# Moving PSUM bank clears for the decode value sums from TensorE to ScalarE, and pairing the squares ahead of the first RMS mean

A Trainium2 kernel in raw Bass, reviewed for correctness before it was run.

## The reference

~~~python
import jax, jax.numpy as jnp
from jax import lax
import numpy as np
D_MODEL = 1024
BATCH = 1
SEQ = 512
DEPTH = 1
DEC_BATCH = 8
DEC_SEQ = 1
PAST_LEN = 4096
PAGE_SIZE = 128
SB_HEADS = 8
SB_HEAD_DIM = 64
SB_WIDTH = SB_HEADS * SB_HEAD_DIM
SB_BLOCK = 128
SB_BIAS_HI = -2.0
SB_BIAS_LO = -10.0
GLA_HEADS = 4
GLA_DK = 64
GLA_DV = 128
GLA_KW = GLA_HEADS * GLA_DK
GLA_VW = GLA_HEADS * GLA_DV
GLA_GATE_RANK = 16
GLA_GATE_TAU = 16.0
GLA_CHUNK = 64
PEER_HEADS = 8
PEER_N_KEYS = 128
PEER_N_EXPERTS = PEER_N_KEYS * PEER_N_KEYS
PEER_TOPK = 16
PEER_QDIM = 256
PEER_HALF = PEER_QDIM // 2
PEER_BLOCK = 256
PLE_DIM = 256
RMS_EPS = 1e-6
_IN_SIZES = (SB_WIDTH, SB_WIDTH, SB_WIDTH,
             GLA_KW, GLA_KW, GLA_VW, GLA_VW,
             GLA_GATE_RANK,
             D_MODEL, D_MODEL)
IN_COLS = sum(_IN_SIZES)
_IN_SPLITS = tuple(int(s) for s in np.cumsum(_IN_SIZES)[:-1])
kernel_name = 'hybrid_stickbreak_gla_peer_step'
def rmsnorm(x, g):
    xf = x.astype(jnp.float32)
    y = xf * lax.rsqrt(jnp.mean(xf * xf, axis=-1, keepdims=True) + RMS_EPS)
    return (y * g.astype(jnp.float32)).astype(x.dtype)
def sb_attend(q, k_segs, v_segs, q_off, k_pos, bias):
    b, tq, h, d = q.shape
    qb = min(SB_BLOCK, tq)
    nq = -(-tq // qb)
    qp = jnp.pad(q, ((0, 0), (0, nq * qb - tq), (0, 0), (0, 0)))
    q_blocks = qp.reshape(b, nq, qb, h, d).transpose(1, 0, 2, 3, 4)
    pos_blocks = (q_off + jnp.arange(nq * qb)).reshape(nq, qb)
    split_pts = [int(s) for s in np.cumsum([kk.shape[1] for kk in k_segs])[:-1]]
    scale = d ** -0.5
    bias_f = bias.astype(jnp.float32)[None, :, None, None]
    def one_block(args):
        qblk, pblk = args
        z = jnp.concatenate([jnp.einsum('bqhd,bkhd->bhqk', qblk, kk) for kk in k_segs],
                            axis=-1).astype(jnp.float32) * scale + bias_f
        mask = k_pos[None, :] < pblk[:, None]
        log_beta = jax.nn.log_sigmoid(z)
        log_keep = jnp.where(mask, jax.nn.log_sigmoid(-z), 0.0)
        later = lax.cumsum(log_keep, axis=3, reverse=True) - log_keep
        w = jnp.where(mask, jnp.exp(log_beta + later), 0.0).astype(qblk.dtype)
        ws = jnp.split(w, split_pts, axis=-1)
        return sum(jnp.einsum('bhqk,bkhd->bqhd', wi, vi) for wi, vi in zip(ws, v_segs))
    out = lax.map(one_block, (q_blocks, pos_blocks))
    return out.transpose(1, 0, 2, 3, 4).reshape(b, nq * qb, h, d)[:, :tq]
def gla_scan(q, k, v, log_a, s0):
    b, t, h, dk = q.shape
    dv = v.shape[-1]
    c = min(GLA_CHUNK, t)
    n = -(-t // c)
    pad = ((0, 0), (0, n * c - t), (0, 0), (0, 0))
    def blocks(a):
        a = jnp.pad(a.astype(jnp.float32), pad)
        return a.reshape(b, n, c, h, a.shape[-1]).transpose(1, 0, 3, 2, 4)
    causal = jnp.tril(jnp.ones((c, c), dtype=bool))
    def step(s, inp):
        qc, kc, vc, ac = inp
        cum = jnp.cumsum(ac, axis=2)
        o = jnp.einsum('bhtd,bhde->bhte', qc * jnp.exp(cum), s)
        diff = jnp.where(causal[:, :, None], cum[:, :, :, None, :] - cum[:, :, None, :, :], -jnp.inf)
        scores = jnp.einsum('bhtd,bhtsd,bhsd->bhts', qc, jnp.exp(diff), kc)
        o = o + jnp.einsum('bhts,bhse->bhte', scores, vc)
        last = cum[:, :, -1:, :]
        s = jnp.exp(last[:, :, 0, :])[..., None] * s + jnp.einsum('bhsd,bhse->bhde', kc * jnp.exp(last - cum), vc)
        return s, o
    s_fin, o = lax.scan(step, s0.astype(jnp.float32), (blocks(q), blocks(k), blocks(v), blocks(log_a)))
    o = o.transpose(1, 0, 3, 2, 4).reshape(b, n * c, h, dv)[:, :t]
    return o.astype(v.dtype), s_fin
def peer(x, w_q, sub_keys, expert_u, expert_v):
    t, d = x.shape
    blk = min(PEER_BLOCK, t)
    nb = -(-t // blk)
    xb = jnp.pad(x, ((0, nb * blk - t), (0, 0))).reshape(nb, blk, d)
    def one_block(xc):
        q = (xc @ w_q).reshape(blk, PEER_HEADS, 2, PEER_HALF)
        s = jnp.einsum('thcd,hcnd->thcn', q, sub_keys).astype(jnp.float32)
        s1, i1 = lax.top_k(s[:, :, 0], PEER_TOPK)
        s2, i2 = lax.top_k(s[:, :, 1], PEER_TOPK)
        cand = (s1[..., :, None] + s2[..., None, :]).reshape(blk, PEER_HEADS, PEER_TOPK * PEER_TOPK)
        top_s, top_c = lax.top_k(cand, PEER_TOPK)
        e = (jnp.take_along_axis(i1, top_c // PEER_TOPK, axis=-1) * PEER_N_KEYS
             + jnp.take_along_axis(i2, top_c % PEER_TOPK, axis=-1))
        g = jax.nn.softmax(top_s, axis=-1)
        act = jax.nn.gelu(jnp.einsum('td,thkd->thk', xc, expert_u[e]).astype(jnp.float32), approximate=False)
        return jnp.einsum('thk,thkd->td', (g * act).astype(xc.dtype), expert_v[e])
    y = lax.map(one_block, xb)
    return y.reshape(nb * blk, d)[:t]
def trunk_layer(h, p, q_off, past_k, past_v, s0, norm1_g, w_in, b_gate, qa_norm_g, ka_norm_g, sb_bias,
                w_alpha, b_alpha, ob_norm_g, w_up_a, w_up_b, w_o, norm2_g, w_peer_q, peer_sub_keys,
                expert_u, expert_v, norm3_g, w_ple, w_ple_gate):
    bsz, t, _ = h.shape
    xn = rmsnorm(h, norm1_g)
    z = xn @ w_in
    qa, ka, va, qb, kb, vb, rb, ab, gza, gzb = jnp.split(z, _IN_SPLITS, axis=-1)
    qa = rmsnorm(qa.reshape(bsz, t, SB_HEADS, SB_HEAD_DIM), qa_norm_g)
    ka = rmsnorm(ka.reshape(bsz, t, SB_HEADS, SB_HEAD_DIM), ka_norm_g)
    va = va.reshape(bsz, t, SB_HEADS, SB_HEAD_DIM)
    new_pos = q_off + jnp.arange(t)
    if past_k is None:
        k_segs, v_segs, k_pos = (ka,), (va,), new_pos
    else:
        k_segs, v_segs = (past_k, ka), (past_v, va)
        k_pos = jnp.concatenate([jnp.arange(past_k.shape[1]), new_pos])
    ya = sb_attend(qa, k_segs, v_segs, q_off, k_pos, sb_bias).reshape(bsz, t, SB_WIDTH)
    qb = qb.reshape(bsz, t, GLA_HEADS, GLA_DK) * (GLA_DK ** -0.5)
    kb = kb.reshape(bsz, t, GLA_HEADS, GLA_DK)
    vb = vb.reshape(bsz, t, GLA_HEADS, GLA_DV)
    log_a = (jax.nn.log_sigmoid((ab @ w_alpha + b_alpha).astype(jnp.float32)) / GLA_GATE_TAU
             ).reshape(bsz, t, GLA_HEADS, GLA_DK)
    ob, s_new = gla_scan(qb, kb, vb, log_a, s0)
    yb = rmsnorm(ob, ob_norm_g).reshape(bsz, t, GLA_VW) * jax.nn.silu(rb)
    ga = jax.nn.sigmoid(gza + b_gate[0])
    gb = jax.nn.sigmoid(gzb + b_gate[1])
    h = h + (ga * (ya @ w_up_a) + gb * (yb @ w_up_b)) @ w_o
    h = h + peer(rmsnorm(h, norm2_g).reshape(bsz * t, D_MODEL), w_peer_q, peer_sub_keys,
                 expert_u, expert_v).reshape(bsz, t, D_MODEL)
    h = h + (p @ w_ple) * jax.nn.sigmoid(rmsnorm(h, norm3_g) @ w_ple_gate)
    return h, ka, va, s_new
def setup_inputs(seed: int = 0) -> dict:
    key = jax.random.key(seed)
    ks = jax.random.split(key, 32)
    f = jnp.float32
    n_pages = PAST_LEN // PAGE_SIZE
    n_used = DEC_BATCH * n_pages
    n_pool = n_used + n_used // 4
    def nrm(k, shape, scale):
        return jax.random.normal(k, shape, f) * scale
    def gain(k, shape):
        return 1.0 + 0.02 * jax.random.normal(k, shape, f)
    page_table = jax.random.permutation(ks[7], n_pool)[:n_used].reshape(DEC_BATCH, n_pages).astype(jnp.int32)
    sb_bias = (jnp.linspace(SB_BIAS_HI, SB_BIAS_LO, SB_HEADS, dtype=f)[None, :]
               + nrm(ks[27], (DEPTH, SB_HEADS), 0.1))
    return {
        'x_prompt': nrm(ks[0], (BATCH, SEQ, D_MODEL), 1.0),
        'x_sample': nrm(ks[1], (DEC_BATCH, DEC_SEQ, D_MODEL), 1.0),
        'p_prompt': nrm(ks[2], (DEPTH, BATCH, SEQ, PLE_DIM), 1.0),
        'p_sample': nrm(ks[3], (DEPTH, DEC_BATCH, DEC_SEQ, PLE_DIM), 1.0),
        'cache_k': nrm(ks[4], (DEPTH, n_pool, PAGE_SIZE, SB_HEADS, SB_HEAD_DIM), 1.0),
        'cache_v': nrm(ks[5], (DEPTH, n_pool, PAGE_SIZE, SB_HEADS, SB_HEAD_DIM), 1.0),
        'state_gla': nrm(ks[6], (DEPTH, DEC_BATCH, GLA_HEADS, GLA_DK, GLA_DV), 0.3),
        'page_table': page_table,
        'norm1_g': gain(ks[8], (DEPTH, D_MODEL)),
        'w_in': nrm(ks[9], (DEPTH, D_MODEL, IN_COLS), D_MODEL ** -0.5),
        'b_gate': nrm(ks[10], (DEPTH, 2, D_MODEL), 0.1),
        'qa_norm_g': gain(ks[11], (DEPTH, SB_HEAD_DIM)),
        'ka_norm_g': gain(ks[12], (DEPTH, SB_HEAD_DIM)),
        'sb_bias': sb_bias,
        'w_alpha': nrm(ks[13], (DEPTH, GLA_GATE_RANK, GLA_KW), GLA_GATE_RANK ** -0.5),
        'b_alpha': nrm(ks[14], (DEPTH, GLA_KW), 0.1),
        'ob_norm_g': gain(ks[15], (DEPTH, GLA_DV)),
        'w_up_a': nrm(ks[16], (DEPTH, SB_WIDTH, D_MODEL), SB_WIDTH ** -0.5),
        'w_up_b': nrm(ks[17], (DEPTH, GLA_VW, D_MODEL), GLA_VW ** -0.5),
        'w_o': nrm(ks[18], (DEPTH, D_MODEL, D_MODEL), D_MODEL ** -0.5),
        'norm2_g': gain(ks[19], (DEPTH, D_MODEL)),
        'w_peer_q': nrm(ks[20], (DEPTH, D_MODEL, PEER_HEADS * PEER_QDIM), D_MODEL ** -0.5),
        'peer_sub_keys': nrm(ks[21], (DEPTH, PEER_HEADS, 2, PEER_N_KEYS, PEER_HALF), PEER_HALF ** -0.5),
        'expert_u': nrm(ks[22], (DEPTH, PEER_N_EXPERTS, D_MODEL), D_MODEL ** -0.5),
        'expert_v': nrm(ks[23], (DEPTH, PEER_N_EXPERTS, D_MODEL), 0.25),
        'norm3_g': gain(ks[24], (DEPTH, D_MODEL)),
        'w_ple': nrm(ks[25], (DEPTH, PLE_DIM, D_MODEL), PLE_DIM ** -0.5),
        'w_ple_gate': nrm(ks[26], (DEPTH, D_MODEL, D_MODEL), D_MODEL ** -0.5),
    }
def reference(x_prompt, x_sample, p_prompt, p_sample, cache_k, cache_v, state_gla, page_table,
              norm1_g, w_in, b_gate, qa_norm_g, ka_norm_g, sb_bias, w_alpha, b_alpha, ob_norm_g, w_up_a,
              w_up_b, w_o, norm2_g, w_peer_q, peer_sub_keys, expert_u, expert_v, norm3_g, w_ple, w_ple_gate):
    dec_b, n_pages = page_table.shape
    past_len = n_pages * PAGE_SIZE
    hp, hs = x_prompt, x_sample
    kp_l, vp_l, sp_l, ks_l, vs_l, ss_l = [], [], [], [], [], []
    for i in range(DEPTH):
        lw = (norm1_g[i], w_in[i], b_gate[i], qa_norm_g[i], ka_norm_g[i], sb_bias[i], w_alpha[i], b_alpha[i],
              ob_norm_g[i], w_up_a[i], w_up_b[i], w_o[i], norm2_g[i], w_peer_q[i], peer_sub_keys[i],
              expert_u[i], expert_v[i], norm3_g[i], w_ple[i], w_ple_gate[i])
        s0 = jnp.zeros((hp.shape[0], GLA_HEADS, GLA_DK, GLA_DV), jnp.float32)
        hp, kp, vp, sp = trunk_layer(hp, p_prompt[i], 0, None, None, s0, *lw)
        past_k = cache_k[i][page_table].reshape(dec_b, past_len, SB_HEADS, SB_HEAD_DIM)
        past_v = cache_v[i][page_table].reshape(dec_b, past_len, SB_HEADS, SB_HEAD_DIM)
        hs, ksn, vsn, ssn = trunk_layer(hs, p_sample[i], past_len, past_k, past_v, state_gla[i], *lw)
        kp_l.append(kp); vp_l.append(vp); sp_l.append(sp)
        ks_l.append(ksn); vs_l.append(vsn); ss_l.append(ssn)
    return (hp, hs, jnp.stack(kp_l), jnp.stack(vp_l), jnp.stack(sp_l),
            jnp.stack(ks_l), jnp.stack(vs_l), jnp.stack(ss_l))
_drawn_inputs = setup_inputs
def setup_inputs(seed=0):
    import zlib
    import numpy as np
    out = dict(_drawn_inputs(seed))
    spreads = {}
    factors = {'b_gate': 3.259,
     'qa_norm_g': 8.0,
     'ka_norm_g': 3.092,
     'ob_norm_g': 3.773,
     'norm2_g': 3.327,
     'norm3_g': 177.901}
    for name, (base, spread) in spreads.items():
        noise = np.random.default_rng([zlib.crc32(name.encode()), seed]).standard_normal(out[name].shape)
        drawn = base * np.exp(spread * noise) if base else spread * noise
        out[name] = __import__('jax').numpy.asarray(drawn.astype(out[name].dtype))
    for name, factor in factors.items():
        out[name] = (out[name] * factor).astype(out[name].dtype)
    return out
~~~

## The kernel before

This version passed the check below.

Parts that the change does not touch are left out, as marked.

~~~python
from contextlib import ExitStack
import numpy as np
import concourse.bass as bass
from concourse import mybir
F32 = mybir.dt.float32
U32 = mybir.dt.uint32
I32 = mybir.dt.int32
ALU = mybir.AluOpType
ACT = mybir.ActivationFunctionType
AX = mybir.AxisListType
P = 128
D = 1024
KD = D // P
SEQ = 512
NB = 8
T = SEQ + NB
HALF = T // 2
HALVES = ((0, HALF), (HALF, T))
NT = SEQ // P
ROWS = [P] * NT + [NB]
PASS_COLS = ((0, 2 * P), (2 * P, T))
PASS_TILES = ((0, 1), (2, 3, NT))
H = 8
HD = 64
GH = 4
GDK, GDV = 64, 128
CHUNK = 64
NCH = SEQ // CHUNK
RANK = 16
TAU = 16.0
PAGES = 32
PAGE_ROW = H * HD
PAGE_COLS = 32
PH = 8
NKEYS = 128
TOPK = 16
SEL = PH * TOPK
PLE = 256
EPS = 1e-6
NEG = -1e30
LOWEST = -3.0e38
HP = P // 2
RING_K = 8
K_PAIRS = RING_K // 2
RING_V = 8
HALF_V = RING_V // 2
V_ROUNDS = PAGES // RING_V
V_EARLY = 5
V_FIRST = V_EARLY * PAGES
V_BANK = (7, 0, 0, 0, 2, 0, 2, 0)
V_NEXT = (False, True, True, True, True, True, False, False)
V_AFTER = {2: 2, 3: 3, 5: 4, 6: 5, 7: 6}
KEYS_BANK = (6, 1, 1, 1)
Z_BANKS = ((2, 3, 4), (5, 6, 7))
Y_BANK = 1
Z_PARTS = (((0, 0),), ((1, 0), (3, 384)), ((2, 0),))
Z_AT = {0: 0, 1: 512, 3: 896, 2: 1024}
Z_COLS = 1280
FOLD_AT = {1: 1, 4: 2}
PAGES_BESIDE = {0: 2, 1: 1, 3: 0, 2: 1}
V_IN_HEADS = (((1, 7),), ((2, 0), (2, 1), (2, 2)), ((2, 3), (2, 4)), ((2, 5), (2, 6), (2, 7)), ((3, 0), (3, 1)),
              ((3, 2), (3, 3)), ((3, 4), (3, 5)), ((3, 6), (3, 7)))
HEAD_KEYS = (5, 5, 5, 5, 5, 5, 4, 4)
GATE_KEYS = (4, 4, 3, 3, 3, 3, 3, 3)
V_IN_GATES = {4: (4, 0), 5: (4, 1), 6: (4, 2), 7: (4, 3)}
V_IN_WO = {0: ((4, 4),), 1: ((4, 5), (5, 0)), 2: ((4, 6), (5, 1)), 3: ((4, 7), (5, 2)), 4: ((5, 3), (5, 4)),
           5: ((5, 5), (5, 6)), 6: ((5, 7), (6, 0)), 7: ((6, 1),)}
V_IN_PQ = {0: (6, 2), 1: (6, 4), 2: (6, 6), 3: (7, 0), 4: (7, 2), 5: (7, 4), 6: (7, 6)}
FOLD_PQ = {1: 5, 5: 6, 8: 7}
FIRST_QUERIES, FIRST_LISTS = 10, 7
QUERIES_AT = ({-1: 9, 0: 10, 1: 11, 3: 12, 4: 13, 5: 14, 6: 15},
              {g: j for j, g in enumerate((49, 50, 51, 52, 55, 56, 57, 58, 61, 62, 63, 64, 67, 68, 69, 70))})
LISTS_AT = ({0: 7, 3: 8, 4: 9, 5: 10, 6: 11, 9: 12, 10: 13, 11: 14, 12: 15},
            {g + 3: j for g, j in QUERIES_AT[1].items()})
PAIRS_AT = {(0, 1): 1, (0, 2): 7, (0, 3): 13, (1, 0): 17, (1, 1): 23, (1, 2): 29, (1, 3): 35,
            (2, 0): 56, (2, 1): 62, (2, 2): 68, (2, 3): 74, (3, 0): 78, (3, 1): 82, (3, 2): 86, (3, 3): 90}
PASS_AT = 11
EMBED_AT = (76, 89, 102)
END_ORDER = (0, 1, 2, 4, 3)
SAMPLE_ROUND = 11
SAMPLES_AT = 92
SAMPLE_STEP = 2 * SAMPLE_ROUND
SAMPLE_LISTS_AT = 77
PAIR_SLOTS = 32
RING_W = 3
RING_G = 8
RING_S = 4
ROUNDS = SEL // RING_G
STEPS = 2 * ROUNDS
S_QA, S_KA, S_QB, S_KB, S_VA, S_VB, S_RB, S_GA, S_GB = 0, 4, 8, 10, 12, 16, 20, 24, 32
S_UP, S_WO, S_PQ, S_END = 40, 48, 56, 72
FRONT = (*range(S_QA, S_KA), *range(S_QB, S_VA), *range(S_VB, S_RB), *range(S_VA, S_VB), *range(S_KA, S_QB), *range(S_RB, S_GA))
FRONT_USES, PASS_USES = len(FRONT), 48
# ... lines 94 to 109 left out
CONSTS = {}
# ... lines 111 to 137 left out
N_CONST = _consts().shape[1] - SEQ
V_G1, V_QG, V_KG, V_BA, V_BG, V_OG, N_VEC = 0, 8, 9, 10, 12, 28, 29
class Steps:
    def __init__(self, eng, own):
        self.eng, self.own, self.count, self.last = eng, own, {}, None
    def also(self, op, *args, signal=None, **kw):
        sem = signal if signal is not None else self.own
        key = sem.name
        self.count[key] = self.count.get(key, 0) + 1
        op(*args, **kw).then_inc(sem, 1)
        self.last = (sem, self.count[key])
    def settle(self):
        if self.last is not None:
            self.eng.wait_ge(*self.last)
    def then(self, op, *args, signal=None, **kw):
        self.settle()
        self.also(op, *args, signal=signal, **kw)
# ... lines 155 to 160 left out
def build(nc, A):
    with ExitStack() as ctx:
        COLS = 53200
        arena = ctx.enter_context(nc.sbuf_tensor("arena", [P, COLS], F32))
        bank = [ctx.enter_context(nc.psum_tensor(f"bank{i}", [P, 512], F32))[:, :] for i in range(8)]
        def sem(name):
            return ctx.enter_context(nc.semaphore(name))
# ... lines 168 to 200 left out
        def view(name):
            a, b = maps[name]
            return arena[:, a:b]
        def cst(name):
            a, b = CONSTS[name]
            return arena[:, maps["consts"][0] + a:maps["consts"][0] + b]
# ... lines 207 to 315 left out
        scratch_s = nc.dram_tensor("scratch_scores", (NB, 16 * NKEYS), F32, kind="Internal").ap()
        scratch_v = nc.dram_tensor("scratch_best", (NB, 16 * TOPK), F32, kind="Internal").ap()
        scratch_i = nc.dram_tensor("scratch_places", (NB, 16 * TOPK), U32, kind="Internal").ap()
        scratch_e = nc.dram_tensor("scratch_expert", (NB, SEL), U32, kind="Internal").ap()
        scratch_g = nc.dram_tensor("scratch_gate", (NB, SEL), F32, kind="Internal").ap()
        scratch_q = nc.dram_tensor("scratch_q", (NB, PAGE_ROW), F32, kind="Internal").ap()
        scratch_x = nc.dram_tensor("scratch_x", (NB, D), F32, kind="Internal").ap()
# ... lines 323 to 332 left out
        AB_ITEM = len(items)
# ... lines 334 to 336 left out
        ALPHA_ITEM = len(items)
        items += [("alpha", m, half) for m in range(2) for half in range(2)]
        VB_ITEM = len(items)
# ... lines 340 to 342 left out
        LATE_ITEM = len(items)
# ... lines 344 to 347 left out
        N_ITEMS = len(items)
# ... lines 349 to 422 left out
        def _(sp):
# ... lines 424 to 428 left out
            for k in range(4):
                sp.dma_start(xT[:, 2 * k:2 * k + 2], A["xT"][:, 2 * k:2 * k + 2]).then_inc(x_landed[k], 16)
                if k == 0:
                    sp.dma_start(vecs[:, 0:N_VEC], A["vecs"]).then_inc(vecs_landed, 16)
# ... lines 433 to 444 left out
            sp.wait_ge(qb_landed, 16)
            sp.dma_start(view("xT")[:, 0:NB * PAGE_ROW], scratch_q.rearrange("b c -> (b c)").partition_broadcast(P)).then_inc(qb_landed, 16)
            stream(8, 16)
            sp.wait_ge(table_landed, 16)
# ... lines 449 to 476 left out
            sp.wait_ge(qk_done, 8)
            sp.dma_start(A["new_kT"].rearrange("(m p) t -> p m t", p=P), qk[:, 4:8]).then_inc(out_done, 16)
            sp.wait_ge(ss_ready, 1)
            sp.dma_start(A["gla_sample"], sstate).then_inc(out_done, 16)
# ... lines 481 to 573 left out
            def put_rows(t):
                sp.wait_ge(y_out, place[t] + 1)
                R = ROWS[t]
# ... lines 577 to 596 left out
        def _(pool):
            c = Steps(pool, pool_steps)
            pool.memset(mean_column, 1.0 / D).then_inc(front_set, 1)
            pool.memset(eps_column, EPS).then_inc(front_set, 1)
            pool.memset(view("abw"), 0.0).then_inc(front_set, 1)
# ... lines 602 to 624 left out
            pool.wait_ge(v_done, NB)
            pool.wait_ge(y_taken, 5)
            for t in range(NT):
                for i in range(rounds_of(t)):
# ... lines 629 to 646 left out
        def _(act):
            c = Steps(act, act_steps)
            A_ = nc.scalar.activation
# ... lines 650 to 662 left out
            def take(i):
# ... lines 664 to 675 left out
                elif kind in ("va", "vb"):
                    o = 0 if kind == "va" else 512
                    R = ROWS[j]
# ... lines 679 to 685 left out
            def squares(j):
# ... lines 687 to 690 left out
                for half, (a, b) in enumerate(HALVES):
                    if half == 0:
                        c.settle()
                    c.also(A_, norm_buffers(j)[0][:, a:b], qk[:, j, a:b], ACT.Square, signal=qksq)
            def roots(j):
                for half, (a, b) in enumerate(HALVES):
                    act.wait_ge(qkmean, 2 * j + half + 1)
                    inverse_root(norm_buffers(j)[1][:, a:b], bank[6 + half][:, 0:HALF], qkstd)
            def key_root(j, half):
                a, b = HALVES[half]
                act.wait_ge(qkmean, 2 * j + half + 1)
                inverse_root(norm_buffers(j)[1][:, a:b], bank[6][:, 0:HALF], qkstd)
            def take_tile(i):
                take(i)
                take(i + 1)
            act.wait_ge(xn_ready, KD)
            for j in range(4):
                take_tile(2 * j)
# ... lines 709 to 714 left out
            act.wait_ge(qb_ready, 1)
            c.also(A_, q_rows, bank[6][0:NB, :], ACT.Copy, signal=qb_taken)
            take(11)
            take_tile(AB_ITEM)
            for i in range(AB_ITEM + 2, VB_ITEM):
                take(i)
            act.wait_ge(la_in, 1)
            c.then(A_, la_tmp, la_tmp, ACT.Exp, scale=-1.0)
            c.then(A_, la_tmp, la_tmp, ACT.Ln, bias=1.0, signal=la_ready)
            for t in range(2):
                take(VB_ITEM + t)
            flat = lambda x: x.rearrange("p m t -> p (m t)")
            act.wait_ge(gla_d, 1)
            c.also(A_, flat(qt), flat(kt), ACT.Exp, scale=1.0 / TAU, signal=gla_e)
            c.then(A_, flat(kt), flat(kt), ACT.Exp, scale=-1.0 / TAU, signal=gla_e)
            c.also(A_, flat(kd), flat(kd), ACT.Exp, scale=1.0 / TAU, signal=gla_e)
            c.also(A_, flat(qe), flat(cum), ACT.Exp, scale=1.0 / TAU, signal=gla_e)
            c.also(A_, sample_decay, la[:, :, SEQ:T], ACT.Exp, scale=1.0 / TAU, signal=gla_e)
            for i in range(VB_ITEM + 2, LATE_ITEM):
                take(i)
            def two_samples(q):
                return zs[:, 512 * q:512 * q + 512]
            def sample_logs(q):
                act.wait_ge(zb_ready, q + 1)
                c.then(A_, part_l, part_l, ACT.Exp, scale=-1.0)
                c.then(A_, part_l, part_l, ACT.Ln, bias=1.0, signal=dec_l)
            def sample_weights(q):
                act.wait_ge(dec_arg, q + 1)
                c.also(A_, two_samples(q), two_samples(q), ACT.Exp, signal=dec_w)
            def take_v(b):
                act.wait_ge(v_done, b + 1)
                if V_NEXT[b]:
                    c.also(A_, v_cols[:, :, b], bank[V_BANK[b]][:, 0:4], ACT.Copy)
                    c.then(A_, bank[V_BANK[b]][:, :], cst("zero").to_broadcast([P, 512]), ACT.Copy, signal=v_taken)
                else:
                    c.also(A_, v_cols[:, :, b], bank[V_BANK[b]][:, 0:4], ACT.Copy, signal=v_taken)
            def take_rows(u):
                for par in range(2):
                    act.wait_ge(o_ready, 2 * u + par + 1)
                    src = bank[2 + par].rearrange("p (tt m c) -> p m tt c", tt=2, m=2)
                    dst = ob[:, :, 256 * u:256 * u + 256].rearrange("p (m par) (tt c) -> p par m tt c", par=2, tt=2)[:, par]
                    c.also(A_, dst, src, ACT.Copy, signal=o_taken)
            late = lambda n: take(LATE_ITEM + n)
            for m in range(2):
                act.wait_ge(kd_tr, m + 1)
                c.also(A_, kdr[:, :, m, :], bank[m].rearrange("p (t c) -> p t c", t=NT), ACT.Copy, signal=kd_rows)
            late(0)
            late(1)
# ... lines 763 to 778 left out
            late(7)
            squares(7)
            key_root(6, 1)
            take_rows(1)
            key_root(7, 0)
            key_root(7, 1)
            late(8)
            late(9)
            for n in range(10, 16):
                late(n)
            for par in range(2):
                act.wait_ge(so_ready, par + 1)
                src = bank[par][:, 0:16].rearrange("p (m b) -> p m b", m=2)
                dst = ob[:, :, SEQ:T].rearrange("p (m par) b -> p par m b", par=2)[:, par]
                c.also(A_, dst, src, ACT.Copy, signal=o_taken)
            take_v(0)
            def ob_square(h):
                c.settle()
                if h == 3:
                    act.wait_ge(yb_ready, 1)
                c.also(A_, ob_tmp[:, h % 3], ob[:, h], ACT.Square, signal=ob_sq)
            def ob_root(h):
                for half, (a, b) in enumerate(HALVES):
                    act.wait_ge(ob_mean, 2 * h + half + 1)
                    inverse_root(ob_tmp[:, h % 3, a:b], bank[4 + half][:, 0:HALF], ob_std)
            logs_and_exps()
            act.wait_ge(qk_done, 8)
            ob_square(0)
            ob_square(1)
            ob_root(0)
            ob_square(2)
# ... lines 810 to 824 left out
            def head_logs(h):
                _, soft = head_area(h)
                c.then(A_, soft, soft, ACT.Exp, scale=-1.0)
                c.then(A_, soft, soft, ACT.Ln, bias=1.0, signal=att_l)
            def head_weights(h):
                logits, _ = head_area(h)
                for n in range(3):
                    w = 512 if n < 2 else 256
                    act.wait_ge(acc_ready, 3 * h + n + 1)
                    c.also(A_, logits[:, 512 * n:512 * n + w], bank[Z_BANKS[h % 2][n]][:, 0:w], ACT.Exp, bias=bias_row[:, h:h + 1], signal=att_w)
            act.wait_ge(yb_ready, GH)
            act.wait_ge(out_done, 16 * 5)
            head_logits(0)
            head_logs(0)
            head_logits(1)
            sample_logs(1)
            head_logs(1)
            for h in range(H):
                head_weights(h)
                if h == 0:
                    sample_weights(1)
                elif h in FOLD_AT:
                    take_v(FOLD_AT[h])
                if h + 2 < H:
                    head_logits(h + 2)
                if h % 2 == 1:
                    act.wait_ge(y_ready, h // 2 + 1)
                    c.also(A_, yaT[:, h // 2, 0:SEQ], bank[Y_BANK][:, :], ACT.Copy, signal=y_taken)
                if h + 2 < H:
                    head_logs(h + 2)
            def gate_sigmoid(p, m, u):
                a, b = PASS_COLS[p]
                n = 16 * p + 2 * m + u
                j = 8 * u + m
                act.wait_ge(gate_ready, n + 1)
                if m >= 2:
                    act.wait_ge(mix_ready, 8 * p + m - 1)
                elif p == 1:
                    act.wait_ge(topk_done, 16)
                    act.wait_ge(mix_ready, 8)
                c.also(A_, gtmp[:, m % 2, u, 0:b - a], bank[4 + u][:, 0:b - a], ACT.Sigmoid, bias=vecs[:, V_BG + j:V_BG + j + 1], signal=gate_taken)
            def second_root(t):
                R, p = ROWS[t], t // 2 if t < NT else 1
                act.wait_ge(wo_taken, 2 + t + 1 if p == 0 else 7 + t - 2 + 1)
                act.wait_ge(mix_ready, 8 * (p + 1))
                c.settle()
                c.also(A_, dump[0:R], h1row(t)[0:R], ACT.Square, accum_out=ssq[0:R, t:t + 1])
                c.then(A_, ssq[0:R, 5 + t:6 + t], ssq[0:R, t:t + 1], ACT.Sqrt, bias=cst("eps")[0:R], scale=1.0 / D, signal=h_std)
            def x2_columns(t):
                p = 0 if t < 2 else 1
                act.wait_ge(wo_ready, 4 if p == 0 else 10)
                col = (t - PASS_TILES[p][0]) * P
                if t < NT:
                    for k2 in range(2):
                        act.wait_ge(x2t_ready, 2 * t + k2 + 1)
                        c.also(A_, xn2T[p][:, 4 * k2:4 * k2 + 4, col:col + P],
                               bank[4 + 2 * (t % 2) + k2].rearrange("p (k c) -> p k c", k=4), ACT.Copy, signal=x2t_taken)
                else:
                    act.wait_ge(x2t_ready, 2 * NT + 1)
                    c.also(A_, xn2T[p][:, :, col:col + NB], bank[4][:, 0:64].rearrange("p (k c) -> p k c", k=8), ACT.Copy, signal=x2t_taken)
            def take_queries(p, j):
                a, b = PASS_COLS[p]
# ... lines 887 to 889 left out
                elif p == 1:
                    act.wait_ge(s_ready, 16)
                c.also(A_, qp[:, j % 2, 0:b - a], bank[4 + j % 2][:, 0:b - a], ACT.Copy, signal=pq_taken)
            def take_scores(p, j):
                act.wait_ge(s_ready, 16 * p + j + 1)
# ... lines 895 to 936 left out
            def h2_root(t):
                R = ROWS[t]
# ... lines 939 to 943 left out
            def x3_half(t, c2):
                R = ROWS[t]
# ... lines 946 to 952 left out
            def ple_sigmoid(t):
                R = ROWS[t]
# ... lines 955 to 993 left out
            for t in range(NT):
                for step in range(steps_of(t)):
# ... lines 996 to 1011 left out
                    for g in (2 * (step % 2), 2 * (step % 2) + 1):
# ... lines 1013 to 1017 left out
                        for s in (2 * g, 2 * g + 1):
                            slot = first_slot(t, i) + s
                            weight = sgate[:, s:s + 1] if samples else (gate_sw[:, t % 2] if s % 2 else gate[:, t])[:, slot:slot + 1]
                            last = A_(coef[:, s:s + 1], weight, ACT.Copy, scale=act_g[:, s:s + 1])
                        last.then_inc(gated, 1)
                        act.wait_ge(gated, n)
                        act.wait_ge(g_used, n)
                        for s in (2 * g, 2 * g + 1):
                            rows, mask = (diag[:, s, 0:NB], cst("sample_of")) if samples else (diag[:, s], cst("ident64"))
                            last = A_(rows, mask, ACT.Copy, scale=coef[:, s:s + 1])
                        last.then_inc(diag_ready, 1)
            last_sum, last_std = ssq[:, NT - 1:NT], ssq[:, 5 + NT - 1:5 + NT]
            x3_half(NT - 1, 0)
            act.wait_ge(h2_ready, NT + 1)
            c.also(A_, fin, h1row(NT - 1), ACT.Square, accum_out=last_sum)
            x3_half(NT - 1, 1)
            c.then(A_, last_std, last_sum, ACT.Sqrt, bias=cst("eps"), scale=1.0 / D, signal=h3_std)
            ple_sigmoid(NT - 1)
        @block.vector
        def _(dve):
            c = Steps(dve, dve_steps)
            V = nc.vector
            def absolute(out, x):
                return V.scalar_tensor_tensor(out=out, in0=x, scalar=-1.0, in1=x, op0=ALU.mult, op1=ALU.max)
            for k in range(1, KD, 2):
                dve.wait_ge(x_landed[k // 2], 16)
                c.also(V.tensor_tensor, qk[:, k], xT[:, k], xT[:, k], ALU.mult, signal=sq_dve)
            dve.wait_ge(vecs_landed, 16)
            rstd = view("zs")[:, 0:T]
            dve.wait_ge(std1, 2)
            for k in range(KD):
                c.also(V.scalar_tensor_tensor, out=xn[:, k], in0=xT[:, k], scalar=vecs[:, V_G1 + k:V_G1 + k + 1], in1=rstd,
                       op0=ALU.mult, op1=ALU.mult, signal=xn_ready)
            dve.wait_ge(consts_landed, 16)
            c.also(V.tensor_scalar, vecs[:, V_QG:V_QG + 1], vecs[:, V_QG:V_QG + 1], HD ** -0.5, None, ALU.mult)
            dve.sem_inc(k_mul, K_PAIRS)
            def head_norm(j):
                gain = V_QG if j < 4 else V_KG
                dve.wait_ge(qkstd, 2 * (j + 1))
                std = qa_std[:, j] if j < 4 else ob_tmp[:, (j - 4) % 3]
                c.then(V.scalar_tensor_tensor, out=qk[:, j], in0=qk[:, j], scalar=vecs[:, gain:gain + 1], in1=std,
                       op0=ALU.mult, op1=ALU.mult, signal=qk_done)
            for j in range(4):
                head_norm(j)
            c.settle()
            dve.sem_inc(v_free, RING_V)
            dve.wait_ge(qb_landed, 32)
            z4 = zs.rearrange("p (b h g) -> p b g h", b=NB, h=H)
            multiplied = [0]
            def sum_heads(n):
                b, first = n // (PAGES // 2), PAGES - 2 - 2 * (n % (PAGES // 2))
                dve.wait_ge(k_mul, K_PAIRS + n + 1)
                V.tensor_reduce(z4[:, b:b + 1, first:first + 2, :].rearrange("p a c h -> p (a c) h"),
                                prod[:, 2 * (n % 2):2 * (n % 2) + 2].rearrange("p u (h d) -> p u h d", d=HD), AX.X, ALU.add).then_inc(k_sum, 1)
            def keys(count):
                for n in range(multiplied[0], multiplied[0] + count):
# ... lines 1074 to 1076 left out
                    if n >= 2:
                        dve.wait_ge(k_sum, n - 1)
                    q = qbc[:, b:b + 1, :].to_broadcast([P, 2, PAGE_ROW])
                    V.tensor_tensor(prod[:, 2 * (n % 2):2 * (n % 2) + 2], kring[:, 2 * i:2 * i + 2], q, ALU.mult).then_inc(k_mul, 1)
                    if n % PAGES:
                        sum_heads(n - 1)
                    if n % PAGES == PAGES - 1:
                        sum_heads(n)
                multiplied[0] += count
            def two_samples(q):
                return zs[:, 512 * q:512 * q + 512]
            def scores_bias(q):
# ... lines 1089 to 1224 left out
            def add_rows(p, half):
                dve.wait_ge(rows_landed, 16 if p == 0 else 48)
                for n, t in enumerate(PASS_TILES[p]):
                    R = ROWS[t]
# ... lines 1229 to 1231 left out
            def second_norm(p):
                dve.wait_ge(second_landed, 32)
                for t in PASS_TILES[p]:
                    R = ROWS[t]
                    dve.wait_ge(h_std, t + 1)
                    c.also(V.reciprocal, rstd2[0:R, t:t + 1], ssq[0:R, 5 + t:6 + t])
                    c.then(V.scalar_tensor_tensor, out=xn2row(t)[0:R], in0=h1row(t)[0:R], scalar=rstd2[0:R, t:t + 1], in1=g2[0:R],
                           op0=ALU.mult, op1=ALU.mult, signal=xn2_ready)
            def two_best(values, best, where, done=None):
                for part in range(2):
                    pick = slice(8 * part, 8 * part + 8)
# ... lines 1243 to 1257 left out
            FIRST_HALF, LAST_HALF, ALL = slice(0, PH // 2), slice(PH // 2, PH), slice(0, PH)
            def select_lists(t, heads):
                R = ROWS[t]
# ... lines 1261 to 1267 left out
            def select_best(t, heads):
                R = ROWS[t]
                each = range(heads.start, heads.stop)
                two_best([cand[0:R, h % 4] for h in each], [top[0:R, 0, h] for h in each], [top_u[0:R, 2, h] for h in each])
            def select_places(t, heads, done):
                R = ROWS[t]
# ... lines 1274 to 1283 left out
            def select_keys(t, part, heads):
                R = ROWS[t]
# ... lines 1286 to 1355 left out
            def residual(t):
                R = ROWS[t]
# ... lines 1358 to 1367 left out
            def third_norm(t):
                R = ROWS[t]
# ... lines 1370 to 1373 left out
            def embed(t):
                R = ROWS[t]
# ... lines 1376 to 1412 left out
            for t in range(NT):
                for step in range(steps_of(t)):
# ... lines 1415 to 1427 left out
                    elif (t, step) == (NT - 1, SAMPLE_STEP + 10):
                        embed(NT)
                    c.settle()
                    for s in range(HALF_V * (step % 2), HALF_V * (step % 2) + HALF_V):
                        dve.wait_ge(g_landed[s], 16 * (t * ROUNDS + i + 1))
                        x_rows = sx if samples else xsw[:, t % 2] if s % 2 else xn2row(t)
                        last = V.tensor_tensor_reduce(gring[:, s, 0:D], gring[:, s, 0:D], x_rows, 1.0, 0.0,
                                                      ALU.mult, ALU.add, dot[:, s:s + 1])
                        if s % 2 == 1:
                            last.then_inc(dots, 1)
# ... lines 1438 to 1442 left out
            for c2, cols in enumerate(last_cols):
                c.then(V.tensor_tensor, last_h[:, cols], last_h[:, cols], bank[c2][:, :], ALU.add)
                c.then(V.tensor_tensor, last_h[:, cols], last_h[:, cols], bank[2 + c2][:, :], ALU.add, signal=h2_ready if c2 else None)
                c.then(V.tensor_tensor, last_row[:, cols], last_h[:, cols], g3[:, cols], ALU.mult, signal=xn3_ready)
            dve.wait_ge(h3_std, NT + 1)
            c.also(V.reciprocal, rstd2[:, 5 + NT - 1:5 + NT], ssq[:, 5 + NT - 1:5 + NT], signal=xn3_ready)
            for c2, cols in enumerate(last_cols):
                dve.wait_ge(ple_ready, embedding_made(NT - 1, c2))
                dve.wait_ge(ple_sig, 2 * place[NT - 1] + c2 + 1)
                c.also(V.tensor_tensor, fin[:, cols], fin[:, cols], bank[embedding_banks(NT - 1)[c2]][:, :], ALU.mult)
                c.then(V.tensor_tensor, last_h[:, cols], last_h[:, cols], fin[:, cols], ALU.add, signal=y_out)
        @block.tensor
        def _(pe):
            mm, tr = nc.tensor.matmul, nc.tensor.transpose
            wide = lambda name: cst(name).to_broadcast([P, P])
            pe.wait_ge(front_set, 2)
            for k in range(KD):
                pe.wait_ge(sq_dve if k % 2 else sq_ready, k // 2 + 1)
                for half, (a, b) in enumerate(HALVES):
                    last = mm(bank[6 + half][:, 0:HALF], mean_column.to_broadcast([P, P]), qk[:, k, a:b], start=(k == 0), stop=(k == KD - 1))
                    if k == KD - 1:
                        last.then_inc(mean1, 1)
            pe.wait_ge(consts_landed, 16)
            def weights(n):
                pe.wait_ge(w_in_slot[n % RING_W], 16 * (n // RING_W + 1))
                return wring[:, n % RING_W]
            def item(i):
                if i >= LATE_ITEM + 2:
                    pe.wait_ge(proj_taken, i - 1)
                elif i >= LATE_ITEM:
                    pe.wait_ge(proj_taken, LATE_ITEM)
                elif i >= 6:
                    pe.wait_ge(proj_taken, i - 5)
                return item_bank(i)
            made_items = [0]
            def project_half(s, half):
                w = weights(FRONT.index(s)).rearrange("p (k c) -> p k c", k=KD)
                a, b = HALVES[half]
                out = item(made_items[0])[:, 0:HALF]
                made_items[0] += 1
                for k in range(KD):
                    if s == S_QA and half == 0:
                        pe.wait_ge(xn_ready, k + 1)
                    last = mm(out, w[:, k], xn[:, k, a:b], start=(k == 0), stop=(k == KD - 1))
                last.then_inc(proj_ready, 1)
            def project(s):
                for half in range(2):
                    project_half(s, half)
            def head_means(j):
# ... lines 1492 to 1497 left out
                for half, (a, b) in enumerate(HALVES):
                    mm(bank[6 + half][:, 0:HALF], cst("mean_head"), sq[:, a:b], start=True, stop=True).then_inc(qkmean, 1)
            def key_mean(j, half):
                a, b = HALVES[half]
                pe.wait_ge(qksq, 2 * (j + 1))
                pe.wait_ge(qkstd, 2 * j + half)
                mm(bank[6][:, 0:HALF], cst("mean_head"), ob_tmp[:, (j - 4) % 3, a:b], start=True, stop=True).then_inc(qkmean, 1)
            for j in range(4):
                project(S_QA + j)
# ... lines 1507 to 1513 left out
            for m in range(4):
                last = tr(bank[6][0:NB, m * P:m * P + P], qk[:, m, SEQ:T], ident)
            last.then_inc(qb_ready, 1)
            project_half(S_QB + 1, 1)
            pe.wait_ge(wab_landed, 96)
            for a, b in HALVES:
                out = item(made_items[0])[:, 0:HALF]
                made_items[0] += 1
                for k in range(KD):
                    rows = slice(32 * (k % 4), 32 * (k % 4) + 32)
                    last = mm(out[rows], abw[:, k], xn[:, k, a:b], start=(k < 4), stop=(k >= 4), skip_group_check=True)
                last.then_inc(proj_ready, 1)
            for j in range(2, 4):
                project(S_QB + j)
            pe.wait_ge(proj_taken, AB_ITEM + 2)
            for m in range(2):
                for a, b in HALVES:
                    mm(item(made_items[0])[:, 0:HALF], alw[:, m * P:m * P + P], abT[:, a:b], start=True, stop=True).then_inc(proj_ready, 1)
                    made_items[0] += 1
            for s0 in (S_VB, S_VA):
                for q in range(4):
                    w = weights(FRONT.index(s0 + q)).rearrange("p (k c) -> p k c", k=2)
                    for t in range(5):
                        out = (item(made_items[0] + t) if q == 0 else bank[(made_items[0] + t) % 6])[0:ROWS[t], :]
                        for kk in range(2):
                            k = 2 * q + kk
                            last = mm(out, xn[:, k, t * P:t * P + ROWS[t]], w[:, kk], start=(k == 0), stop=(k == KD - 1))
                        if q == 3:
                            last.then_inc(proj_ready, 1)
                    if q < 3:
                        last.then_inc(kstep, 1)
                made_items[0] += 5
            def later_keys(q):
                pe.wait_ge(dec_sp, q + 1)
                late = lambda x: x.rearrange("p (r g) -> p r g", g=PAGES)
                out = bank[KEYS_BANK[q]][:, :]
                mm(out, cst("neg_tri"), part_l, start=True, stop=True)
                mm(late(out)[:, :, 1:PAGES], wide("neg_one"), late(part_sum)[:, :, 0:PAGES - 1],
                   start=False, stop=True, skip_group_check=True).then_inc(dec_z, 1)
            w4 = zs.rearrange("p (b h g) -> p b g h", b=NB, h=H)
            zrow = cst("zero").to_broadcast([P, 512])
            def v_page(b, n, group):
                slot, landed, count = value_slot(b * PAGES + n)
                pe.wait_ge(landed, count)
                at = PAGE_COLS * group
                mm(bank[V_BANK[b]][at:at + H, :], w4[:, b, PAGES - 1 - n], slot, start=False, stop=True,
                   skip_group_check=True).then_inc(v_free if b < V_EARLY else v_wide_free, 1)
            def v_half(b, half):
                if half == 0:
                    pe.wait_ge(dec_w, b // 2 + 1)
                    if b in V_AFTER:
                        pe.wait_ge(v_taken, V_AFTER[b])
                    else:
                        mm(bank[V_BANK[b]][:, :], wide("zero"), zrow, start=True, stop=True)
                for s in range(HALF_V):
                    v_page(b, half * HALF_V + s, s)
            def v_halves(b, first, end):
                for half in range(first, end):
                    v_half(b, half)
            def v_fold(b):
                pe.wait_ge(v_masked, b + 1)
                for m in range(4):
                    last = mm(bank[V_BANK[b]][:, m:m + 1], v_own[b % 2][:, m * P:m * P + P], cst("one"), start=True, stop=True)
                last.then_inc(v_done, 1)
            pe.wait_ge(proj_taken, LATE_ITEM)
            pe.wait_ge(gla_in, 1)
            for m in range(2):
                for t in range(NT):
                    last = tr(bank[m][:, t * P:t * P + P], kd[:, m, t * P:t * P + P], ident)
# ... lines 1583 to 1585 left out
            def gla_scores(u):
                if u == 1:
                    pe.wait_ge(o_taken, 2)
                for tt in range(2):
                    for m in range(2):
                        t = slice((2 * u + tt) * P, (2 * u + tt) * P + P)
                        for par in range(2):
                            last = mm(bank[2 + par][:, (2 * tt + m) * P:(2 * tt + m) * P + P], kt[qrow(par), m, t], qt[qrow(par), m, t],
                                      start=True, stop=True)
                            if tt == 1 and m == 1:
                                last.then_inc(sc_ready, 1)
            def gla_updates(u):
# ... lines 1598 to 1600 left out
                for tt in range(2):
                    for m in range(2):
                        for c2 in range(2):
                            for par in range(2):
# ... lines 1605 to 1607 left out
                                last = mm(bank[c2][qrow(par), (2 * tt + m) * P:(2 * tt + m) * P + P],
                                          kdr[rows, t, m, 64 * par:64 * par + 64], vab[rows, t, 512 + h * P:512 + h * P + P],
                                          start=True, stop=True)
                last.then_inc(u_ready, 1)
            def gla_rows(u):
# ... lines 1613 to 1630 left out
            def sample_values(b):
                if b == 0:
                    pe.wait_ge(states_done, 2)
                elif b >= 2:
                    pe.wait_ge(vb_taken, b - 1)
                mm(bank[b % 2][:, :], ident[0:NB, b:b + 1].to_broadcast([NB, P]), vab[0:NB, NT, 512:1024], start=True, stop=True).then_inc(vb_ready, 1)
            gla_scores(0)
            late(0)
# ... lines 1639 to 1683 left out
            pe.wait_ge(proj_taken, N_ITEMS)
            pe.wait_ge(o_taken, 6)
            for h in range(GH):
                pe.wait_ge(ob_sq, h + 1)
                if h >= 1:
                    pe.wait_ge(ob_std, 2 * h)
                for half, (a, b) in enumerate(HALVES):
                    mm(bank[4 + half][:, 0:HALF], wide("mean_gdv"), ob_tmp[:, h % 3, a:b], start=True, stop=True).then_inc(ob_mean, 1)
                v_half(1, h)
            pe.wait_ge(qk_done, 8)
            pe.wait_ge(o_taken, 6)
            pe.wait_ge(ob_std, 2 * GH)
            pe.wait_ge(dec_arg, 1)
            def head_scores(h):
                m, rows = h // 2, qrow(h % 2)
                for j, parts in enumerate(Z_PARTS):
# ... lines 1700 to 1703 left out
                    mask = cst("neg_mask").rearrange("p (a c) -> p a c", a=1).to_broadcast([P, len(parts), P])
                    mm(blocks, ident, mask, start=False, stop=True, skip_group_check=True).then_inc(z_ready, 1)
            def head_sums(h):
                at = 2 * Z_COLS * (h % 2) + Z_COLS
                soft = tmp[:, at:at + Z_COLS]
                pe.wait_ge(att_sp, h + 1)
                for j, parts in enumerate(Z_PARTS):
# ... lines 1711 to 1717 left out
                    last.then_inc(acc_ready, 1)
            def head_values(h, beside=None):
                m, rows = h // 2, qrow(h % 2)
                pages = 0
                at = 2 * Z_COLS * (h % 2)
                if m >= 1:
                    pe.wait_ge(y_taken, m)
                for j, parts in enumerate(Z_PARTS):
                    pe.wait_ge(att_w, 3 * h + j + 1)
# ... lines 1727 to 1796 left out
            def x2_transposes(t):
                R = ROWS[t]
# ... lines 1799 to 1820 left out
            def scores(p, j):
# ... lines 1822 to 1830 left out
                last.then_inc(s_ready, 1)
            pe.wait_ge(y_taken, 4)
            pe.wait_ge(att_w, 3 * H)
            for m in range(8):
# ... lines 1835 to 1863 left out
            def x3_transposes(t):
                R = ROWS[t]
# ... lines 1866 to 1875 left out
            def ple_piece(t, c2, part):
                R = ROWS[t]
# ... lines 1878 to 1886 left out
            def ple_embedding(t):
                R = ROWS[t]
# ... lines 1889 to 1964 left out
def kernel(x_prompt, x_sample, p_prompt, p_sample, cache_k, cache_v, state_gla, page_table, norm1_g, w_in, b_gate,
# ... lines 1966 to 1986 left out
    vecs = np.concatenate([
        col(n(norm1_g)[0]), np.tile(n(qa_norm_g)[0], 2)[:, None], np.tile(n(ka_norm_g)[0], 2)[:, None],
# ... lines 1989 to 2015 left out
    for name, a in feeds.items():
        arrays[name + "_in"] = np.ascontiguousarray(a)
        aps[name] = nc.dram_tensor(name + "_in", a.shape, mybir.dt.from_np(a.dtype), kind="ExternalInput").ap()
    for name, shape in outs.items():
        aps[name] = nc.dram_tensor(name + "_out", shape, F32, kind="ExternalOutput").ap()
# ... lines 2021 to 2030 left out
~~~

## The change

The change takes work off TensorE. The three zero matmuls that opened the decode value sums in banks 7, 0 and 2 become ScalarE copies of zero, and page matmuls with `start=False` then add onto them, as later samples already do after `take_v`. For the first norm, VectorE adds each odd square to its even neighbour, so the mean needs four accumulation steps per half instead of eight. Existing semaphores (among them `dec_w`, `o_taken`, `y_taken`, `sq_ready`, `sq_dve`) carry the new orderings.

~~~diff
--- before.py
+++ after.py
@@ -737,11 +737,15 @@
             def sample_logs(q):
                 act.wait_ge(zb_ready, q + 1)
                 c.then(A_, part_l, part_l, ACT.Exp, scale=-1.0)
                 c.then(A_, part_l, part_l, ACT.Ln, bias=1.0, signal=dec_l)
+            def clear_bank(b, signal):
+                c.also(A_, bank[b][:, :], cst("zero").to_broadcast([P, 512]), ACT.Copy, signal=signal)
             def sample_weights(q):
                 act.wait_ge(dec_arg, q + 1)
-                c.also(A_, two_samples(q), two_samples(q), ACT.Exp, signal=dec_w)
+                if q == 0:
+                    clear_bank(V_BANK[0], None)
+                c.then(A_, two_samples(q), two_samples(q), ACT.Exp, signal=dec_w)
             def take_v(b):
                 act.wait_ge(v_done, b + 1)
                 if V_NEXT[b]:
                     c.also(A_, v_cols[:, :, b], bank[V_BANK[b]][:, 0:4], ACT.Copy)
@@ -790,8 +794,9 @@
                 act.wait_ge(so_ready, par + 1)
                 src = bank[par][:, 0:16].rearrange("p (m b) -> p m b", m=2)
                 dst = ob[:, :, SEQ:T].rearrange("p (m par) b -> p par m b", par=2)[:, par]
                 c.also(A_, dst, src, ACT.Copy, signal=o_taken)
+            clear_bank(V_BANK[1], o_taken)
             take_v(0)
             def ob_square(h):
                 c.settle()
                 if h == 3:
@@ -846,8 +851,11 @@
                 elif h in FOLD_AT:
                     take_v(FOLD_AT[h])
                 if h + 2 < H:
                     head_logits(h + 2)
+                if h == H - 1:
+                    clear_bank(V_BANK[4], None)
+                    c.settle()
                 if h % 2 == 1:
                     act.wait_ge(y_ready, h // 2 + 1)
                     c.also(A_, yaT[:, h // 2, 0:SEQ], bank[Y_BANK][:, :], ACT.Copy, signal=y_taken)
                 if h + 2 < H:
@@ -1040,9 +1048,11 @@
             def absolute(out, x):
                 return V.scalar_tensor_tensor(out=out, in0=x, scalar=-1.0, in1=x, op0=ALU.mult, op1=ALU.max)
             for k in range(1, KD, 2):
                 dve.wait_ge(x_landed[k // 2], 16)
-                c.also(V.tensor_tensor, qk[:, k], xT[:, k], xT[:, k], ALU.mult, signal=sq_dve)
+                c.also(V.tensor_tensor, qk[:, k], xT[:, k], xT[:, k], ALU.mult)
+                dve.wait_ge(sq_ready, k // 2 + 1)
+                c.then(V.tensor_tensor, qk[:, k], qk[:, k], qk[:, k - 1], ALU.add, signal=sq_dve)
             dve.wait_ge(vecs_landed, 16)
             rstd = view("zs")[:, 0:T]
             dve.wait_ge(std1, 2)
             for k in range(KD):
@@ -1455,12 +1465,12 @@
         def _(pe):
             mm, tr = nc.tensor.matmul, nc.tensor.transpose
             wide = lambda name: cst(name).to_broadcast([P, P])
             pe.wait_ge(front_set, 2)
-            for k in range(KD):
-                pe.wait_ge(sq_dve if k % 2 else sq_ready, k // 2 + 1)
+            for k in range(1, KD, 2):
+                pe.wait_ge(sq_dve, k // 2 + 1)
                 for half, (a, b) in enumerate(HALVES):
-                    last = mm(bank[6 + half][:, 0:HALF], mean_column.to_broadcast([P, P]), qk[:, k, a:b], start=(k == 0), stop=(k == KD - 1))
+                    last = mm(bank[6 + half][:, 0:HALF], mean_column.to_broadcast([P, P]), qk[:, k, a:b], start=(k == 1), stop=(k == KD - 1))
                     if k == KD - 1:
                         last.then_inc(mean1, 1)
             pe.wait_ge(consts_landed, 16)
             def weights(n):
@@ -1550,9 +1560,8 @@
                 mm(out, cst("neg_tri"), part_l, start=True, stop=True)
                 mm(late(out)[:, :, 1:PAGES], wide("neg_one"), late(part_sum)[:, :, 0:PAGES - 1],
                    start=False, stop=True, skip_group_check=True).then_inc(dec_z, 1)
             w4 = zs.rearrange("p (b h g) -> p b g h", b=NB, h=H)
-            zrow = cst("zero").to_broadcast([P, 512])
             def v_page(b, n, group):
                 slot, landed, count = value_slot(b * PAGES + n)
                 pe.wait_ge(landed, count)
                 at = PAGE_COLS * group
@@ -1562,10 +1571,12 @@
                 if half == 0:
                     pe.wait_ge(dec_w, b // 2 + 1)
                     if b in V_AFTER:
                         pe.wait_ge(v_taken, V_AFTER[b])
-                    else:
-                        mm(bank[V_BANK[b]][:, :], wide("zero"), zrow, start=True, stop=True)
+                    elif b == 1:
+                        pe.wait_ge(o_taken, 7)
+                    elif b == 4:
+                        pe.wait_ge(y_taken, 4)
                 for s in range(HALF_V):
                     v_page(b, half * HALF_V + s, s)
             def v_halves(b, first, end):
                 for half in range(first, end):
~~~

## The check

The check is the build for the chip, then a run in the instruction-level simulator with its race detector on. The run must end, and the outputs must be finite and agree with the reference within bounds. The ways it can end:

A. it passes
B. a data race: two accesses to the same memory (SBUF, PSUM or DRAM) that nothing orders, a PSUM bank conflict among them
C. a semaphore race: a wait that different increments can meet, or an increment or clear that is not ordered with a wait and can change what the wait sees
D. deadlock or hang: instructions wait on each other for ever, whether the build finds the cycle, the simulator stops, or the run times out
E. NaN or inf turns up in an output or on the way
F. wrong values: finite, but they differ from the reference by more than the check allows
G. a read of memory that was never written or still holds another tile's data, or an access out of bounds
H. the build refuses the kernel: no space, an operand or instruction that the hardware rules do not allow, or a check of the builder such as low-precision accumulation
I. the chip stops the program with an error

## The review, before the run

**Same-engine order before each clear (least trust).** `clear_bank` uses `c.also`, so ScalarE does not settle before it overwrites a bank.
- Bank 7 was last read by ScalarE in `roots(3)`. The chain `qkstd` → `qk_done` → `qb_ready` comes back to ScalarE long before `sample_weights(0)`.
- Bank 0 is read by the `par == 0` copy of the `so_ready` loop. Only the `par == 1` copy lies between that read and `clear_bank(V_BANK[1], o_taken)`, and nothing visible makes ScalarE wait for the read.
- Bank 2 is read in `head_weights(6)`. Five ScalarE instructions and waits on `acc_ready` follow before the clear.

The last two are write-after-read on one in-order engine. The Trainium skill's VectorE page on perf modes reports stale data for a same-engine read-after-write; a later write behind an earlier streaming read is a weaker hazard. The older code does settle in such places: `c.then` in `take_v`, and `dve.wait_ge(k_sum, n - 1)`. If the detector wants a semaphore here, bank 0 fails first. The gated-coefficient loop already lets one increment on the second instruction cover the first, so in-order completion is accepted.

**Clear to first page matmul.**
- Bank 7: the Exp after the clear is issued with `c.then`, which waits for the clear. It raises `dec_w`, and PE waits `dec_w >= 1`. Ordered.
- Bank 0: `o_taken` gets 2+2 from `take_rows` and 2 from the sample rows, so the clear is number 7. PE waits `o_taken, 7`; the older waits for 2 and 6 keep their meaning.
- Bank 2: clear, `c.settle()`, then the fourth `y_taken`. PE waits `y_taken, 4`. Ordered.

**Other users of these banks.**
- Bank 7: key means and the first key sums use bank 6, and projections before the late group use `% 6`. The late projections appear to alternate between two banks, apparently 4 and 5, so nothing visible touches bank 7 between the clear and sample 0.
- Bank 0: VectorE's reads of the broadcast values should precede the sample-row matmuls that raise `so_ready`. The clear comes after `so_ready >= 2`.
- Bank 2: its last attention use is head 6. Gates use banks 4 and 5. The up-projection cannot use bank 2 at m=4..7, where sample 4 already lives there, so it presumably does not at m=0..3.

**Written-bits.** ScalarE leaves the bits alone, as the Trainium skill's PSUM page says, and names zero as the only safe seed. Bits may be set for only 260 columns of bank 7, while banks 0 and 2 have other patterns. A set bit adds to 0 and a clear bit overwrites, then sets. Each group has its own quadrant (`at = 32 * group`) and writes all 512 columns. Rows 8–31 of each quadrant hold ScalarE's zeros, so the masked read sees no NaN. Samples 2, 3, 5, 6 and 7 already run this way.

**Squares.** For k=1,3,5,7 VectorE waits `sq_ready` 1..4, the counts PE used for the even blocks. The add is `c.then`, so the odd square has landed. `sq_dve` still rises once per odd k, and PE waits 1..4. `start=(k == 1)` opens the sum and k=7 raises `mean1` twice. All eight blocks are counted once. Later writes of `qk` follow `xn_ready`, hence these reads.

**Deadlock.** The bank 0 clear needs only `so_ready` and sits before `take_v(0)`. PE's wait for 7 adds no cycle. ScalarE's squares come from the input loads, so VectorE's new wait ends. The bank 2 clear needs no later PE work.

**Builder and numerics.** ScalarE already writes zero to whole fp32 banks in `take_v`. `zrow` has no other visible use; a hidden one would stop the build. Reassociating the fp32 sum of squares is harmless.

Chances: A 0.52, B 0.37, C 0.01, D 0.02, E 0.01, F 0.03, G 0.01, H 0.02, I 0.01.

Forecast: A.

## The result

The version failed with a data race.

~~~text
RaceCondition: Single-core race (core 0)
WRITE(bank0) without proper synchronization with prior op READ(bank0) which is Activation instruction #123, but this WRITE is only synchronized with Activation instructions through #120.
Prior Instruction I-6655 : ACT Activation wait:S[so_ready]>=1 out=[dt.float32@arena_set+31582:[[53200, 128], [1040, 2], [1, 8]]] in=[dt.float32@bank0_set:[[512, 128], [1, 16]], 0, 1, 0] func=ActivationFunctionType.Copy  update:S[o_taken]++1
Current Instruction I-6658 : ACT Activation out=[dt.float32@bank0_set:[[512, 128], [1, 512]]] in=[dt.float32@arena_set+1379:[[53200, 128], [0, 512]], 0, 1, 0] func=ActivationFunctionType.Copy  update:S[o_taken]++1
~~~

## The repair

A later version passed the same check. Against the failing version:

~~~diff
--- before.py
+++ after.py
@@ -733,19 +733,19 @@
             for i in range(VB_ITEM + 2, LATE_ITEM):
                 take(i)
             def two_samples(q):
                 return zs[:, 512 * q:512 * q + 512]
             def sample_logs(q):
                 act.wait_ge(zb_ready, q + 1)
                 c.then(A_, part_l, part_l, ACT.Exp, scale=-1.0)
                 c.then(A_, part_l, part_l, ACT.Ln, bias=1.0, signal=dec_l)
             def clear_bank(b, signal):
-                c.also(A_, bank[b][:, :], cst("zero").to_broadcast([P, 512]), ACT.Copy, signal=signal)
+                c.then(A_, bank[b][:, :], cst("zero").to_broadcast([P, 512]), ACT.Copy, signal=signal)
             def sample_weights(q):
                 act.wait_ge(dec_arg, q + 1)
                 if q == 0:
                     clear_bank(V_BANK[0], None)
                 c.then(A_, two_samples(q), two_samples(q), ACT.Exp, signal=dec_w)
             def take_v(b):
                 act.wait_ge(v_done, b + 1)
                 if V_NEXT[b]:
                     c.also(A_, v_cols[:, :, b], bank[V_BANK[b]][:, 0:4], ACT.Copy)
~~~

## Why

The fault is on the ScalarE queue, in the clear of bank 0. The helper issues the zero copy with `c.also(A_, bank[b][:, :], ...)`, and `also` in the `Steps` class never waits. Of the two, `then` calls `settle` first, which waits for the last semaphore and count issued through the same `Steps` object.

The order of events on ScalarE is as follows.

1. The `so_ready` loop, trip `par == 0`, waits `so_ready >= 1` and copies `bank[par][:, 0:16]`, which is bank 0, into `ob`. It raises `o_taken`. This is the tool's Activation instruction #123, with 16 columns read.
2. Trip `par == 1` waits `so_ready >= 2` and copies from bank 1. It is also issued with `c.also`. Its wait is on a count that does not depend on ScalarE having finished trip 0.
3. `clear_bank(V_BANK[1], o_taken)` writes all 512 columns of bank 0, since `V_BANK[1]` is 0. It carries no wait.

Nothing between the read and the write tells ScalarE that the read has completed. The tool therefore reports that the write "is only synchronized with Activation instructions through #120", while the read is #123. The read does raise `o_taken`, but ScalarE does not wait on it before the clear.

The semaphore that follows the clear was correct. The two `take_rows` calls give four increments and the sample rows two, so the clear is the seventh, and TensorE waits `o_taken, 7`. That orders the clear against the page matmuls after it. The fault is on the other side, between the clear and the reader before it.

The repair changes one word: `c.also` becomes `c.then` in `clear_bank`. At this call, `last` is the `par == 1` copy with `o_taken` at count 6. Waiting for 6 needs every earlier increment, including the one from the bank 0 read, so the race is closed by count and does not lean on in-order completion. This is a cure, not a way to quiet the check: a true completion wait now stands between read and write. The counts after it are unchanged, so TensorE's wait for 7 still names the clear.

The same word also changes the clears of bank 7 and bank 2. Before the bank 2 clear, `last` is the final `att_w` of head 7, count 24, and that count includes the read of bank 2 in `head_weights(6)`.

The paired squares, the `start=(k == 1)` change and the TensorE waits in `v_half` are untouched by the repair and passed with it.

The evidence does not settle whether the detector would also have reported the bank 2 clear, because the run stopped at bank 0. In the visible ScalarE code no `settle` falls between the head 6 read and that clear; an ordering through TensorE would depend on lines that are left out. The bank 7 clear must come earlier in ScalarE's order, since `take_v(0)` needs sample 0's values and hence `dec_w`, and the report does not name it.

## On a chip

Harm on a chip is not shown: the read covers only 16 columns, another ScalarE copy lies between it and the clear, and no run or page measures a ScalarE write overtaking an earlier ScalarE read. The Trainium skill's page "ScalarE: Activation LUTs" says that back-to-back ACTIVATEs overlap by about 93 ns, so issue order alone does not prove the read complete. If the clear did win, zeros could enter columns `SEQ:T` of `ob`, which hold the samples.

## The review in hindsight

The review put this place first, described it correctly ("nothing visible makes ScalarE wait for the read") and even said "bank 0 fails first". It gave B 0.37 and then forecast A.

The step that went wrong is "The gated-coefficient loop already lets one increment on the second instruction cover the first, so in-order completion is accepted." That loop contains `act.wait_ge(gated, n)`. It shows that one awaited completion may stand for earlier instructions. It does not show that a later instruction is ordered when nothing is awaited, and at the clear nothing is.

The review also called a write after a read "a weaker hazard"; the check made no allowance for that. The two lines the review quoted as precedents pointed the other way. `take_v` reads a bank with `c.also` and zeroes the same bank with `c.then` on the same engine. `dve.wait_ge(k_sum, n - 1)` holds VectorE back before it overwrites the half of `prod` that VectorE itself reads in `sum_heads(n - 2)`. Both guard a write after a read on one engine, in a kernel that passed, and the new clear had neither.

## What to carry to other kernels

When a clear or refill moves to the engine that last read the buffer, look for a wait on that read's completion before the write; in this check, ScalarE's program order did not count as one. A semaphore the clear raises can order only later work that waits on it, so check both sides of the new instruction. A wait that covers several earlier instructions is precedent only for places that also have a wait.
